# A change to a kernel

A Trainium2 kernel in raw Bass. Each change is traced through the code before it is run; then its result is given, and at the end why.

## The inputs

From the reference program:

~~~python
D_MODEL = 1024
BATCH = 1
SEQ = 512
DEPTH = 1
HEAD_DIM = 64
N_ATTN_HEADS = 8
ATTN_WIDTH = N_ATTN_HEADS * HEAD_DIM
N_SGU_GROUPS = 8
SGU_GROUP_DIM = 64
SGU_WIDTH = N_SGU_GROUPS * SGU_GROUP_DIM
MIX_WIDTH = ATTN_WIDTH + SGU_WIDTH
IN_WIDTH = 3 * ATTN_WIDTH + 2 * SGU_WIDTH
DILATION_PATTERNS = ((128, 1), (512, 4), (2048, 16))
SGU_CHUNK = 128
ROPE_THETA = 500000.0
ROT_DIM = HEAD_DIM // 4
N_GROUPS = 4
EXPERTS_PER_GROUP = 8
TOP_K = 2
EXPERT_FF = 256
LN_EPS = 1e-5
NEG_INF = -1e30
DEEPNORM_ALPHA = (2 * DEPTH) ** 0.25
DEEPNORM_BETA = (8 * DEPTH) ** -0.25
DEPTH_2 = 2
GRID_W = 64
CTX_LEN = 256
N_EVEN = (DEPTH_2 + 1) // 2
N_ODD = DEPTH_2 // 2
EPS = 1e-6
ROPE_BASE = 10000.0
CHUNK = 128
Q_BLOCK = 128
RET_HEADS = 8
RET_DK = 64
RET_DV = 64
RET_WIDTH = RET_HEADS * RET_DV
SSD_HEADS = 8
SSD_HEADDIM = 64
SSD_INNER = SSD_HEADS * SSD_HEADDIM
SSD_GROUPS = 2
SSD_STATE = 128
SSD_CONV = 5
CONV_CH = SSD_INNER + 2 * SSD_GROUPS * SSD_STATE
MLA_HEADS = 16
def setup_inputs(seed=0):
    out = dict(first_inputs(seed))
    for name, value in second_inputs(seed + 1).items():
        if name != "x":
            out[name + "_2"] = value
    return out
def setup_inputs(seed=0):
    import zlib
    import numpy as np
    out = dict(_drawn_inputs(seed))
    spreads = {}
    factors = {'sgu_ln_b': 7.937,
     'b_group': 8.0,
     'b_expert': 8.0,
     'ssd_conv_b_2': 6.224,
     'ssd_d_2': 8.0,
     'ssd_norm_w_2': 8.0,
     'ret_gn_w_2': 8.0,
     'mla_q_norm_w_2': 8.0,
     'mla_kv_norm_w_2': 8.0,
     'final_norm_w_2': 2.79}
    for name, (base, spread) in spreads.items():
        noise = np.random.default_rng([zlib.crc32(name.encode()), seed]).standard_normal(out[name].shape)
        drawn = base * np.exp(spread * noise) if base else spread * noise
        out[name] = jnp.asarray(drawn.astype(out[name].dtype))
    for name, factor in factors.items():
        out[name] = (out[name] * factor).astype(out[name].dtype)
    return out
~~~

## The kernel

This version passes the check below. Parts that the changes do not touch are left out, as marked.

~~~python
import numpy as np
import concourse.bass as bass
from concourse import mybir
P = 128
F32 = mybir.dt.float32
F32R = mybir.dt.float32r
I32 = mybir.dt.int32
U32 = mybir.dt.uint32
NTILE = 16
ALU = mybir.AluOpType
ACT = mybir.ActivationFunctionType
AX = mybir.AxisListType.X
# ... lines 13 to 15 left out
EPS1, EPS2 = 1e-5, 1e-6
# ... lines 17 to 47 left out
FOLLOWS = dict(
# ... lines 49 to 71 left out
    pT_dve=("masked", 32), q_pe_low=("conv", 8), h2=("h1", 4), result=("h2", 4), combined=("logit", 4), selected=("chosen", 1),
    token_ids=("selected", 1), conv_w=("wsp_m", 1), log_a=("conv_w", 1), cums_used=("log_a", 1), neg_cum=("cums_used", 1))
class Lane:
# ... lines 75 to 80 left out
    def settle(self):
        if self.last:
            self.wait_ge(*self.last)
    def up(self, ins, sig):
        sig = sig or self.own
        assert sig.before is None or self.raised[sig.before[0]] == sig.before[1]
        n = self.raised[sig.name] = self.raised.get(sig.name, 0) + 1
        self.last = (sig, n)
        return ins.then_inc(sig.sem, 1)
    def tt(self, dst, a, b, op, inc=None):
        return self.up(self.e.tensor_tensor(dst, a, b, op), inc)
    def ts(self, dst, a, s1, s2, op0, op1=None, inc=None):
        if op1 is None:
            return self.up(self.e.tensor_scalar(dst, a, s1, None, op0), inc)
        return self.up(self.e.tensor_scalar(dst, a, s1, s2, op0, op1), inc)
    def stt(self, dst, a, s, b, op0, op1, inc=None):
        return self.up(self.e.scalar_tensor_tensor(dst, a, s, b, op0, op1), inc)
    def red(self, dst, a, op, neg=False, inc=None):
        return self.up(self.e.tensor_reduce(dst, a, AX, op, negate=neg), inc)
    def recip(self, dst, a, inc=None):
        return self.up(self.e.reciprocal(dst, a), inc)
    def copy(self, dst, src, inc=None):
        return self.up(self.e.tensor_copy(dst, src), inc)
    def fn(self, dst, src, f, inc=None, **kw):
        return self.up(self.e.activation(dst, src, f, **kw), inc)
    def cast(self, dst, src, inc=None):
        return self.up(self.e.copy(dst, src), inc)
    def mul(self, dst, src, by, inc=None):
        return self.up(self.e.mul(dst, src, by), inc)
    def acc(self, out, pairs, inc=None):
# ... lines 111 to 114 left out
    def each(self, outs, inc=None):
# ... lines 116 to 148 left out
    def __init__(self, name, sem, base, before=None):
        self.name, self.sem, self.base, self.before = name, sem, base, before
# ... lines 151 to 171 left out
def program(nc, A, out):
    S = Sems(nc, FOLLOWS)
# ... lines 174 to 181 left out
    gate, sm = at("gate", 7792, 2048), at("sm", 9840, 292)
# ... lines 183 to 204 left out
    hl = H[:, 0:4096].rearrange("p (t d) -> p t d", t=4)
    ht = H[:, :].rearrange("p (t d) -> p t d", t=6)
    ss = sm[:, 280:292]
# ... lines 208 to 291 left out
    ffn_pieces(0)
    MLA = len(U)
    pieces512(W1[:, 0:512], lambda c: (S("cq_a"), 4))
    piece(W1[:, 512:768], (S("cq_b"), 4))
    piece(W1[:, 768:1024], (S("ckv"), 6))
    piece(W1[:, 1024:1056], (S("kpe"), 2))
    UQ = []
    for hf in range(2):
        UQ.append(len(U))
        for j in range(3):
            piece(wuq[256 * j:256 * j + 256, 768 * hf:768 * hf + 768], (S("k_nope" if j else "q_nope"), 4 * hf + 4))
        piece(wukv[:, 1024 * hf:1024 * hf + 1024], (S("k_nope"), 4 * hf + 4))
    MWO = len(U)
    WOH = [HI[:, 0:2048], HI[:, 2048:4096], H_r[:, 4096:6144], Xr[:, 2560:4608]]
    for c in range(2):
        for r in range(2):
            piece(A["mla_w_out_2"][0][512 * r:512 * r + 512, 512 * c:512 * c + 512], (S("outp1"), 4 * c + 4), WOH[2 * c + r], True)
    ffn_pieces(1)
    n_split, n_low, hi_had = 0, [0, 0], {}
    for n, u in enumerate(U):
        u["slot"], u["turn"] = n % 4, 16 * (n // 4 + 1)
        u["raw"] = ring[:, 2048 * (n % 4):2048 * (n % 4) + u["k"] * u["n"]]
        if u["hi"] is not None:
            n_split += 1
            u["ord"] = n_split
            n_low[u["pool"]] += 1
            u["low_ord"] = n_low[u["pool"]]
            u["low"] = rest[:, 2048 * (n % 4):2048 * (n % 4) + 2048]
            u["hi_free"] = hi_had.get(id(u["hi"]))
            hi_had[id(u["hi"])] = u["freed"]
    def cut(u, x):
        return x.rearrange("p (k n) -> p k n", k=u["k"])
    def fetch(s, n, *after):
        u = U[n]
        if n >= 4:
            s.wait_ge(*U[n - 4]["freed"])
        for x in after:
            s.wait_ge(*x)
        s.e.dma_start(cut(u, u["raw"]), u["src"].rearrange("(k p) n -> p k n", p=P)).then_inc(S(f"piece{u['slot']}").sem, 16)
    def landed(x, n):
        x.wait_ge(S(f"piece{U[n]['slot']}"), U[n]["turn"])
        return cut(U[n], U[n]["raw"])
    def high(a, n, *after):
        u = U[n]
        landed(a, n)
        if u["hi_free"]:
            a.wait_ge(*u["hi_free"])
        for x in after:
            a.wait_ge(*x)
        a.cast(u["hi"], u["raw"], inc=S("high"))
    def low(v, n):
        u = U[n]
        v.wait_ge(S("high"), u["ord"])
        v.tt(u["low"], u["raw"], u["hi"].bitcast(F32), ALU.subtract, inc=S("low"))
    def high_part(a, n, q):
        u, s_ = U[n], slice(512 * q, 512 * q + 512)
        landed(a, n)
        a.cast(u["hi"][:, s_], u["raw"][:, s_], inc=S("high") if q == 3 else None)
    def low_part(g, n, q):
        u, s_ = U[n], slice(512 * q, 512 * q + 512)
        g.wait_ge(S("high"), u["ord"])
        g.tt(u["low"][:, s_], u["raw"][:, s_], u["hi"][:, s_].bitcast(F32), ALU.subtract, inc=S("low_p") if q == 3 else None)
    def parts(p, n):
        p.wait_ge(S("low_p" if U[n]["pool"] else "low"), U[n]["low_ord"])
        return cut(U[n], U[n]["hi"]), cut(U[n], U[n]["low"])
    def ask(v):
        v.wait_ge(S("val"), v.raised[S("arg").name])
    def answer(a, dst, src, f, **kw):
        a.wait_ge(S("arg"), a.raised.get(S("val").name, 0) + 1)
        a.fn(dst, src, f, inc=S("val"), **kw)
    def count(x, name):
        return x.raised.get(S(name).name, 0)
    def rope(v, x, heads, width, r0, half, cs, sn, u, w, inc):
        xr = x.rearrange("p (h d) -> p h d", d=width)[:, :, r0:r0 + 2 * half].rearrange("p h (a f) -> p h a f", a=2)
        uu = u[:, 0:heads * 2 * half].rearrange("p (h a f) -> p h a f", a=2, f=half)
        ww = w[:, 0:heads * 2 * half].rearrange("p (h a f) -> p h a f", a=2, f=half)
        shape = [P, heads, 2, half]
        v.settle()
        v.tt(uu, xr, cs.unsqueeze(1).unsqueeze(1).to_broadcast(shape), ALU.mult)
        v.tt(ww, xr, sn.unsqueeze(1).unsqueeze(1).to_broadcast(shape), ALU.mult)
# ... lines 372 to 383 stand in the diff
        c.stt(x, x, mv[:, 0:1], g, ALU.subtract, ALU.mult)
        ask(v)
        v.recip(rs, rs)
        c.stt(x, x, rs, b, ALU.mult, ALU.add, inc=inc)
    def ln_act(a, scratch):
        answer(a, scratch[:, 14:15], scratch[:, 14:15], ACT.Sqrt)
    bcol = H[:, 4096:4192]
    early = [[gate[:, :], AT[:, 4096:6144]], [R[:, 8192:10240], MIX[:, 0:2048]]]
    def ada_fetch(s, c):
        s.wait_ge(S("ada_row"), c - 1)
        for r in range(2):
            s.e.dma_start(early[c % 2][r].rearrange("p (k n) -> p k n", k=4),
                          A["w_ada_2"][c // 12][512 * r:512 * r + 512, 512 * (c % 12):512 * (c % 12) + 512].rearrange("(k p) n -> p k n", p=P)).then_inc(
                S(f"ada_w{c % 2}").sem, 16)
    def ada_weights(p, c):
        if c < 16:
            p.wait_ge(S(f"ada_w{c % 2}"), 32 * (c // 2 + 1))
            return [x.rearrange("p (k n) -> p k n", k=4) for x in early[c % 2]]
        return [landed(p, ADA[c - 16] + r) for r in range(2)]
    arow, sel24 = H[:, 4224:4736], H[:, 5168:5200]
    cTv = H[:, 4736:5168].rearrange("p (k s) -> p k s", k=8)
    ada_bank = lambda l: 5 - l
    def ada_pe(p, c):
        if c < 24:
            w, b, q = ada_weights(p, c), ada_bank(c // 12), c % 12
            p.wait_ge(S("bcol"), 1)
            for i in range(2):
                for j in range(4):
                    k = 2 * j + i
                    ins = p.e.matmul(PS[32 * j:32 * j + 32, 512 * b:512 * b + 512], cTv[:, k, 22 - 2 * q:54 - 2 * q], w[k // 4][:, k % 4, :],
                                     start=q == 0 and i == 0, stop=q == 11 and i == 1)
            p.up(ins, S("ada_row"))
        if c in (12, 24):
            p.wait_ge(S("ada_copy"), c // 12)
            p.each([(bk(ada_bank(c // 12 - 1), 24, 24 * b), arow[:, 128 * b:128 * b + 128], sel24[:, 0:24]) for b in range(4)], S("ada_T"))
    def ada_act(a, c):
        if c in (11, 23):
            a.wait_ge(S("ada_row"), c + 1)
            a.wait_ge(S("ada_T"), c // 12)
            a.cast(arow, bk(ada_bank(c // 12)), inc=S("ada_copy"))
    def ada_dve(v, c):
        if c in (12, 24):
            l = c // 12 - 1
            cut4 = lambda x: x.rearrange("p (c b) -> p c b", b=4)
            v.wait_ge(S("ada_T"), l + 1)
            for b in range(4):
                v.tt(adav[l].rearrange("p (c b) s -> p c b s", b=4)[:, :, b, :], bk(ada_bank(l), 24, 24 * b).rearrange("p (c s) -> p c s", s=2),
                     cut4(bcol[:, 48 * l:48 * l + 48])[:, :, b].unsqueeze(2).to_broadcast([P, 12, 2]), ALU.add)
            v.settle()
            for q in (8, 32):
                v.ts(adav[l][:, q:q + 8, :], adav[l][:, q:q + 8, :], 1.0, None, ALU.add, inc=S("ada_add") if q == 32 else None)
    dl, dlw, dz, sA, sB, CU, ET = (sm[:, 66 + 16 * j:82 + 16 * j] for j in range(7))
    la, WW, la2, ET2 = sm[:, 192:208], sm[:, 208:224], sm[:, 264:272], sm[:, 272:280]
    cond = X[0:16, 0:128]
    xH, xL = (Z[:, a_:a_ + 4096].rearrange("p (k t) -> p k t", k=8) for Z, a_ in ((ATr, 0), (MIXr, 2048)))
    posi, posf = X[:, 0:4].bitcast(I32), X[:, 4:8]
    lnc = X[:, 4096:6144].rearrange("p (t s) -> p t s", t=4)
    wsp = X[:, 1024:2048].rearrange("p (g s) -> p g s", g=8)
    wspT = X[:, 2048:3072].rearrange("p (g t) -> p g t", g=8)
    bsp = X[:, 640:648]
    rows = X[:, 3072:4096]
    ang, kk, rr = X[:, 32:64], X[:, 64:96], X[:, 96:128]
    sin1, cos1 = X[:, 128:160], X[:, 160:192]
    ra, rb = X[:, 192:320], X[:, 320:448]
    def begin_sp(s):
        def tile(j):
            s.e.dma_start(hl[:, j, :], A["x"][0][128 * j:128 * j + 128, :]).then_inc(S(f"x_in{j}").sem, 16)
        s.e.dma_start(con[:, 0:128], A["con"][:, 0:128]).then_inc(S("ident").sem, 16)
        tile(0)
        fetch(s, 0)
        for j in range(1, 4):
            tile(j)
        fetch(s, 1)
        s.e.dma_start(con[:, 128:1338], A["con"][:, 128:1338]).then_inc(S("in").sem, 16)
        s.e.dma_start(dl, row(A["ret_decay_logit_2"][0].rearrange("a h -> (a h)"), 16)).then_inc(S("in").sem, 16)
        ada_fetch(s, 0)
    def begin_pe(p):
        p.wait_ge(S("ident"), 16)
        for q in range(8):
            j, b = q // 2, q % 2
# ... lines 464 to 469 left out
            p.turns([(bk((q + 1) % 8, 128, 128 * k), hl[:, j, 128 * (4 * b + k):128 * (4 * b + k) + 128]) for k in range(4)], ident, S("x_T"))
# ... lines 471 to 476 left out
        a.fn(cond, cond, ACT.Silu, inc=S("cond"))
# ... lines 478 to 539 left out
    LNS1 = X[:, 448:464]
# ... lines 541 to 600 left out
    def proj1_act(a):
        for n in range(10):
# ... lines 603 to 609 left out
            for t in range(4):
# ... lines 611 to 626 left out
                else:
                    a.fn(vst[:, t, :], bk(t), ACT.Gelu, inc=S("act1"))
                    ln_act(a, LNS1)
# ... lines 630 to 633 left out
    def proj1_dve(v):
# ... lines 635 to 641 left out
        for n in range(10):
# ... lines 643 to 651 left out
            for t in range(4):
# ... lines 653 to 661 left out
                elif n == 9:
                    v.wait_ge(S("act1"), 13 + t)
                    ln_dve(v, vst[:, t, :], 512, rows[:, 0:512], rows[:, 512:1024], EPS1, LNS1, S("vs_norm"))
# ... lines 665 to 678 left out
    ml = lambda n: (sm[:, 2 * (n % 8):2 * (n % 8) + 1], sm[:, 2 * (n % 8) + 1:2 * (n % 8) + 2])
    ADA_AT = [n for n in range(35) if n % 8 in (4, 6)]
    ml1 = lambda n: (sm[:, 2 * (n % 16):2 * (n % 16) + 1], sm[:, 2 * (n % 16) + 1:2 * (n % 16) + 2])
    l8 = [sm[:, 16 * j:16 * j + 16].rearrange("p (n c) -> p n c", c=2)[:, :, 1] for j in range(2)]
    inv8 = [sm[:, 32 + 8 * j:40 + 8 * j] for j in range(2)]
# ... lines 684 to 785 left out
    lnr = X[:, 1024:5120]
# ... lines 787 to 790 left out
    def out1_sp(s):
# ... lines 792 to 794 left out
        for j, nm in enumerate(("ln1_g", "ln1_b")):
            s.e.dma_start(lnr[:, 1024 * j:1024 * j + 1024], row(A[nm][0], 1024)).then_inc(S("in3").sem, 16)
# ... lines 797 to 801 left out
    def out1_pe(p):
# ... lines 803 to 807 left out
        def turn(t):
            p.wait_ge(S("h1"), t + 1)
            for b in range(2):
                p.wait_ge(S("h1_T_copy"), 2 * t + b - 1)
                p.turns([(bk(5 + b, 128, 128 * j), hl[:, t, 128 * (4 * b + j):128 * (4 * b + j) + 128]) for j in range(4)],
                        ident, S("h1_T"))
        def logits(t):
            p.wait_ge(S("h1_T_copy"), 2 * t + 2)
            p.wait_ge(S("logit"), t - 1)
            p.wait_ge(S("in3"), 144)
            p.acc(bk(3 + t % 2, 36), [(hT[:, k, 128 * t:128 * t + 128], wr[:, k, :]) for k in range(8)], inc=S("logit_m"))
        def half(g, r):
            c, t = g // 4, g % 4
            if r == 0:
                p.wait_ge(S("added1"), g - 2)
            wh, wl = parts(p, W_O + 2 * c + r)
            for k in range(4 * r, 4 * r + 4):
                p.wait_ge(S("m_low"), k + 1)
                ts_ = slice(128 * t, 128 * t + 128)
                for i, (x, w) in enumerate(three([(mH[k][:, ts_], mL[:, k, ts_])], [(wh[:, k % 4, :], wl[:, k % 4, :])])):
                    ins = p.e.matmul(bk(g % 3), x, w, start=k == 0 and i == 0, stop=k == 7 and i == 2)
            if r:
                p.up(ins, S("out1"))
        for g in range(3):
            half(g, 0)
        for c in range(2):
            for t in range(4):
                g = 4 * c + t
                if g == 2:
                    p.wait_ge(S("ada_add"), 2)
                    p.turns([(PS[0:16, 512 * 7 + 128 * j:512 * 7 + 128 * j + 128], adav[l][:, 8 * m:8 * m + 8, :].rearrange("p c s -> p (c s)"))
                             for j, (l, m) in enumerate(GATES)], ident, S("gate_T"))
                if g >= 3:
                    half(g, 0)
                half(g, 1)
                if c and t >= 2:
                    logits(t - 2)
                if c and t:
                    turn(t - 1)
        logits(2)
        keep_busy(p, 7, 7)
        turn(3)
        keep_busy(p, 7, 3)
        logits(3)
        keep_busy(p, 7, 22)
    def out1_act(a):
        high(a, W_O)
        m_high(a, 3)
        high(a, W_O + 1)
        for k in range(4):
            a.wait_ge(S("mix_T"), k + 1)
            a.cast(mH[4 + k], bk(MIXB[k]), inc=S("mix_T_copy"))
        high(a, W_O + 2)
        high(a, W_O + 3)
        def copies(t):
            for b in range(2):
                a.wait_ge(S("h1_T"), 2 * t + b + 1)
                a.cast(hT[:, 4 * b:4 * b + 4, 128 * t:128 * t + 128], bk(5 + b).rearrange("p (k t) -> p k t", k=4), inc=S("h1_T_copy"))
        a.wait_ge(S("gate_T"), 1)
        a.cast(grow, PS[0:16, 512 * 7:512 * 8], inc=S("gate_copy"))
        for t in range(4):
            if t:
                copies(t - 1)
            ln_act(a, LNS1)
        copies(3)
    def out1_dve(v):
        def logit(t):
            v.wait_ge(S("logit_m"), t + 1)
            v.tt(lg[:, t, :], bk(3 + t % 2, 36), br, ALU.add, inc=S("logit"))
        low(v, W_O)
        m_low(v, 3)
        ada_dve(v, 24)
        low(v, W_O + 1)
        for k in range(4):
            v.wait_ge(S("mix_T_copy"), k + 1)
            v.tt(mL[:, 4 + k, :], bk(MIXB[k]), mH[4 + k].bitcast(F32), ALU.subtract, inc=S("m_low"))
        v.wait_ge(S("in3"), 144)
        for c in range(2):
            for t in range(4):
                g = 4 * c + t
                if g in (1, 2):
                    low(v, W_O + 1 + g)
# ... lines 890 to 897 stand in the diff
        logit(3)
    GATES = [(l, m) for l in range(2) for m in (2, 5)]
    grow = H[0:16, 4224:4736]
    def gates_kept(g):
        g.wait_ge(S("gate_copy"), 1)
        for j, lm in enumerate(GATES):
            for s_ in range(2):
                g.e.dma_start(gd[lm][s_, :].rearrange("(k p) -> k p", p=P),
                              grow[s_:16:2, 128 * j:128 * j + 128]).then_inc(S("gate_kept").sem, 16)
    def gates_rows(g, l, m, n):
        g.wait_ge(S("gate_kept"), 128)
        for s_ in range(n):
            g.e.dma_start(gv[l][m][:, s_, :], row(gd[l, m][s_, :], D)).then_inc(S(f"gate{l}{m}").sem, 16)
    def out1_pool(g):
        gates_kept(g)
        for t in range(4):
            g.wait_ge(S("h1"), t + 1)
            g.e.dma_start(h1d[128 * t:128 * t + 128, :], hl[:, t, :]).then_inc(S("h1_kept").sem, 16)
    wgu_all = A["w_gate_up"][0].rearrange("g e (p k) n -> (g e) p k n", p=P)
    wd_all = A["w_down"][0].rearrange("g e (p k) n -> (g e) p k n", p=P)
    eji = sm[:, 0:64].bitcast(I32)
    idx = sm[:, 224:256].bitcast(U32)
    tidx, didx = idx[:, 0:16], idx[:, 16:32]
    rt0 = X[:, 5264:6144]
    gm, ge, oh, ky, km, ps = (rt0[:, 16 * j:16 * j + 16] for j in range(6))
    w1c, w2c, dd = km[:, 8:12], km[:, 12:16], gm[:, 12:16]
    A1, A2, AS = (MIX[:, 128 * j:128 * j + 128] for j in range(3))
    AS5 = MIX[:, 256:416]
    v32 = lambda a: a.rearrange("p (t n) -> p t n", t=4)
    at_row = MIX[:, 960:1984].rearrange("p (n i) -> p n i", n=8)
    of_tile = rt0[:, 448:704].rearrange("p (n j c) -> p n j c", n=8, j=2)
    sel = [(MIX[:, 960 + 128 * n:1088 + 128 * n], rt0[:, 448 + 32 * n:480 + 32 * n]) for n in range(8)]
    def route_pe(p):
        p.wait_ge(S("chosen"), 1)
        tile = lambda q, n: v32(AS)[:, q, :].unsqueeze(1).to_broadcast([P, n, 32])
        p.e.matmul(bk(0, 160), C["U"], AS5, start=True, stop=False)
        for q in range(4):
            ins = p.e.matmul(bk(0, 160).rearrange("p (t n) -> p t n", t=5)[:, q + 1:5, :], ones, tile(q, 4 - q),
                             start=False, stop=q == 3)
        p.up(ins, S("ranks"))
        keep_busy(p, 7, 38)
        p.wait_ge(S("selected"), 1)
        p.acc(bk(1, 32), sel, inc=S("row_ids"))
        keep_busy(p, 7, 22)
    def route_act(a):
        answer(a, ge, ge, ACT.Exp)
        answer(a, dd, dd, ACT.Exp)
    def route_dve(v):
        gl = lg[:, :, 0:4]
        el = lg[:, :, 4:36].rearrange("p t (g e) -> p t g e", g=4)
        v4 = lambda a: a.rearrange("p (t g) -> p t g", t=4)
        v8 = lambda a: a.rearrange("p (t e) -> p t e", t=4)
        v4d = lambda a: a.rearrange("p (t g e) -> p t g e", t=4, g=4)
        b4 = lambda a, n: a.unsqueeze(2).to_broadcast([P, 4, n])
        c = Chain(v)
        c.red(gm[:, 0:4], gl, ALU.max)
        c.tt(v4(oh), gl, b4(gm[:, 0:4], 4), ALU.is_equal)
        c.tt(v4(ky), v4(oh), C["rank4"].unsqueeze(1).to_broadcast([P, 4, 4]), ALU.mult)
        c.red(km[:, 0:4], v4(ky), ALU.max)
        c.tt(v4(oh), v4(ky), b4(km[:, 0:4], 4), ALU.is_equal)
        es, e1, o1, o2, kk8, e2 = (rt0[:, 96 + 32 * j:128 + 32 * j] for j in range(6))
        big = rt0[:, 320:448]
        bv = big.rearrange("p (t g e) -> p t g e", t=4, g=4)
        ohb = v4(oh).unsqueeze(3).to_broadcast([P, 4, 4, 8])
        c.tt(bv, el, ohb, ALU.mult)
        c.red(v8(es), big.rearrange("p (t g e) -> p t e g", t=4, g=4), ALU.add)
        m1, m2 = gm[:, 4:8], gm[:, 8:12]
        def first_of(dst, src, m):
            c.tt(v8(dst), v8(src), b4(m, 8), ALU.is_equal)
            c.tt(v8(kk8), v8(dst), C["rank8"].unsqueeze(1).to_broadcast([P, 4, 8]), ALU.mult)
            c.red(km[:, 4:8], v8(kk8), ALU.max)
            c.tt(v8(dst), v8(kk8), b4(km[:, 4:8], 8), ALU.is_equal)
        c.red(m1, v8(es), ALU.max)
        first_of(o1, es, m1)
        c.stt(e2, o1, -3e38, es, ALU.mult, ALU.add)
        c.red(m2, v8(e2), ALU.max)
        first_of(o2, e2, m2)
        v.wait_ge(S("logit_m"), 4)
        v.up(v.e.memset(AS5[:, 128:160], 0.0), None)
        c.tt(v4d(A1), ohb, v8(o1).unsqueeze(2).to_broadcast([P, 4, 4, 8]), ALU.mult)
        c.tt(v4d(A2), ohb, v8(o2).unsqueeze(2).to_broadcast([P, 4, 4, 8]), ALU.mult)
        c.tt(AS, A1, A2, ALU.add, inc=S("chosen"))
# ... lines 980 to 999 left out
        incl, before, taken = pad[1][:, 0, 16:48], pad[1][:, 0, 15:47], pad[1][:, 1, 16:48]
# ... lines 1001 to 1043 left out
        v.ts(idx, bk(1, 32), 4096.0, None, ALU.add, inc=S("token_ids"))
# ... lines 1045 to 1054 left out
        c.tt(dd, m2, m1, ALU.subtract, inc=S("arg"))
# ... lines 1056 to 1080 left out
    SLOTS = [(Z[:, a_:a_ + 2048], (S(w_), n)) for Z, a_, w_, n in (
        (ring, 0, "out1", 8), (R, 6144, "o", 4), (R, 2048, "out1", 8), (HIw, 0, "out1", 4), (HIw, 2048, "out1", 4),
        (X, 3072, "masked", 32), (X, 1024, "h1", 4), (gate, 0, "out1", 8), (ring, 2048, "out1", 8), (ring, 4096, "out1", 4),
# ... lines 1084 to 1089 left out
    before = lambda m: m - AHEAD if m < AHEAD + 9 else m - NS
# ... lines 1091 to 1110 left out
    def experts_sp(s):
# ... lines 1112 to 1116 left out
        for j, nm in enumerate(("ln2_g", "ln2_b")):
            s.e.dma_start(lnr[:, 2048 + 1024 * j:3072 + 1024 * j], row(A[nm][0], 1024)).then_inc(S("in4").sem, 16)
# ... lines 1119 to 1153 left out
        def up(j, third):
            g, b = j // 2, 2 + j % 2
            p.wait_ge(*(spill_ready if j % 2 else home_ready)(g, third))
            for k in range(4):
                for c in range(4):
                    ins = p.e.matmul(PS[32 * c:32 * c + 32, 512 * b:512 * b + 512], hgT[j % 2][:, 4 * third + k, 32 * c:32 * c + 32],
                                     expert_slot(g, third, c)[:, k, :], start=third == 0 and k == 0, stop=third == 1 and k == 3)
            p.up(ins, S("up"))
# ... lines 1162 to 1217 left out
    def experts_act(a):
        def scaled():
            a.wait_ge(S("h1_kept"), 64)
            for t in range(4):
                a.mul(hl[:, t, :], hl[:, t, :], ALPHA, inc=S("scaled"))
# ... lines 1223 to 1244 left out
        a.fn(sm[:, 64:65], ones[:, 0:1], ACT.Silu)
# ... lines 1246 to 1469 left out
    def qkv_act(a):
# ... lines 1471 to 1488 left out
        def keep(t):
            a.wait_ge(S("h2"), t + 1)
            a.e.dma_start(hd[128 * t:128 * t + 128, :], hl[:, t, :]).then_inc(S(f"h2_kept{t}").sem, 16)
# ... lines 1492 to 1550 left out
    def qkv_dve(v):
        g2, b2 = lnr[:, 2048:3072], lnr[:, 3072:4096]
        stat, mv, rs = LNS2[:, 0:12], LNS2[:, 12:14], LNS2[:, 14:15]
        c = Chain(v)
        def combine(t):
            x, (ca, cb) = hl[:, t, :], cmb[2 * (t % 2):2 * (t % 2) + 2]
# ... lines 1557 to 1561 left out
            for j in range(2):
                v.up(v.e.bn_stats(stat[:, 6 * j:6 * j + 6], x[:, 512 * j:512 * j + 512]), None)
            v.settle()
            v.up(v.e.bn_aggr(mv, stat), None)
            c.ts(rs, mv[:, 1:2], EPS1, None, ALU.add, inc=S("arg"))
        def norm(t):
            x = hl[:, t, :]
# ... lines 1569 to 1588 left out
        m8 = sm[:, 256:264]
# ... lines 1590 to 1631 left out
    sel32 = sm[:, 224:256]
# ... lines 1633 to 1685 left out
    later, sooner, left = X[:, 4472:4600], X[:, 6016:6144], sm[:, 64:192]
# ... lines 1687 to 1691 left out
        c.tt(u, x, u, ALU.min, inc=S("arg"))
        ask(v)
        c.ts(w, u, 1.0, None, ALU.add, inc=S("arg"))
# ... lines 1695 to 1719 left out
        c.ts(ET2, la2, 128.0, None, ALU.mult, inc=S("arg"))
# ... lines 1721 to 1725 left out
        a.fn(ET2, ET2, ACT.Exp, inc=S("val"))
# ... lines 1727 to 1964 left out
    def conv_act(a):
        a.wait_ge(S("params"), 144)
        a.fn(ea, alog, ACT.Exp, inc=S("exp_a"))
        softplus_act(a, X[:, 5632:5728], X[:, 5728:5824], sm[:, 32:128])
# ... lines 1969 to 2005 left out
    def conv_dve(v):
        v.wait_ge(S("exp_a"), 1)
        c = Chain(v)
        softplus_dve(v, fl(dt), 96, X[:, 5632:5728], X[:, 5728:5824], sm[:, 32:128], sm[:, 128:224])
# ... lines 2010 to 2326 left out
    def back_pool(g):
# ... lines 2328 to 2330 left out
        for t in range(4):
            g.wait_ge(S(f"h2_kept{t}"), 16)
            g.e.dma_start(hl[:, t, :], hd[128 * t:128 * t + 128, :]).then_inc(S("back").sem, 16)
# ... lines 2334 to 2480 left out
    def ffn_dve(v, l, end):
# ... lines 2482 to 2492 left out
        for c in range(2):
            for t in range(nt):
                g = nt * c + t
                x = ADDX[l][g % 2]
                hv = ht[:, t, 512 * c:512 * c + 512]
# ... lines 2498 to 2505 left out
                v.tt(hv, hv, x, ALU.add, inc=S(f"res_add{l}"))
# ... lines 2507 to 3281 left out
~~~

## The check

Each version is built for the chip and then run in the instruction-level simulator with its race detector on. The run must end, and the outputs must be finite and agree with the reference within bounds. A version can fail by a data race, a semaphore race, a deadlock, NaN or inf, wrong values, a read of memory that it has not written, or a refusal by the build. The simulator fills memory that was never written with NaN and refuses most reads of bytes that still belong to an earlier tile.

## Change 1, to the kernel above

~~~diff
--- before.py
+++ after.py
@@ -372,12 +372,15 @@
         v.settle()
         v.tt(xr[:, :, 0, :], uu[:, :, 0, :], ww[:, :, 1, :], ALU.subtract)
         v.tt(xr[:, :, 1, :], uu[:, :, 1, :], ww[:, :, 0, :], ALU.add, inc=inc)
-    def ln_dve(v, x, n, g, b, eps, scratch, inc):
+    def ln_dve(v, x, n, g, b, eps, scratch, inc, stats=None):
         stat, mv, rs = scratch[:, 0:12], scratch[:, 12:14], scratch[:, 14:15]
         c = Chain(v)
         v.settle()
+        if stats is not None:
+            stat = stats
         for j in range(n // 512):
-            v.up(v.e.bn_stats(stat[:, 6 * j:6 * j + 6], x[:, 512 * j:512 * j + 512]), None)
+            if stats is None or j:
+                v.up(v.e.bn_stats(stat[:, 6 * j:6 * j + 6], x[:, 512 * j:512 * j + 512]), None)
         v.settle()
         v.up(v.e.bn_aggr(mv, stat[:, 0:6 * (n // 512)]), None)
         c.ts(rs, mv[:, 1:2], eps, None, ALU.add, inc=S("arg"))
@@ -890,8 +893,12 @@
                 hv = hl[:, t, 512 * c:512 * c + 512]
                 v.wait_ge(S("out1"), g + 1)
                 v.stt(hv, hv, ALPHA, bk(g % 3), ALU.mult, ALU.add, inc=S("added1"))
+                halves = sm[:, 12 * t:12 * t + 12]
                 if c:
-                    ln_dve(v, hl[:, t, :], 1024, lnr[:, 0:1024], lnr[:, 1024:2048], EPS1, LNS1, S("h1"))
+                    ln_dve(v, hl[:, t, :], 1024, lnr[:, 0:1024], lnr[:, 1024:2048], EPS1, LNS1, S("h1"), halves)
+                else:
+                    v.settle()
+                    v.up(v.e.bn_stats(halves[:, 0:6], hv), None)
                     if t >= 2:
                         logit(t - 2)
         logit(2)
~~~

### Trace

**Step 1. The hunks in order.**
- Hunk 1, signature: `ln_dve` gains `stats=None`.
- Hunk 1, body: when `stats` is given, `stat` becomes that view in place of `scratch[:, 0:12]`, and the `bn_stats` for j = 0 is skipped. `mv` and `rs` stay in `scratch`. The semaphore "arg" is untouched.
- Hunk 2, `out1_dve`: `halves = sm[:, 12 * t:12 * t + 12]` is defined for each t, covering sm columns 0 to 47.
- Hunk 2, `if c:` arm: `ln_dve` receives `halves`.
- Hunk 2, new `else:` arm: `v.settle()`, then a `bn_stats` of `hv` into `halves[:, 0:6]`.
- - Hunk 2, context: the line `if t >= 2:` keeps its indentation of twenty columns, with `logit(t - 2)` under it, but the `else:` at sixteen columns now stands above them. The semaphores involved are "logit_m" and "logit", and the banks are 3 and 4.

**Step 2. Does the other caller of `ln_dve` still work?**
`proj1_dve` passes eight arguments after `v`'s position is counted, ending with `LNS1, S("vs_norm")`, so `stats` is None. Then `stat` is `scratch[:, 0:12]` and `if stats is None or j:` is true for every j. With n = 512 the loop runs once, as before. That caller is unchanged.

**Step 3. Are the statistics the right ones?**
For c = 0 and tile t, `hv` is `hl[:, t, 0:512]`. The `stt` has just written it, and `v.settle()` waits on the count of that instruction, "added1". The `bn_stats` therefore reads settled values, which matters because the Trainium skill, in its VectorE page, says that queue order alone does not make a same-engine read after write safe. For c = 1 the j = 1 call reads `x[:, 512:1024]` and writes `stat[:, 6:12]`. The aggregate reads `stat[:, 0:12]`, which is `halves`. Columns 0 to 5 come from the c = 0 pass over the same elements, and nothing rewrites the first half in between. The arithmetic holds, and the operands are fp32 in SBUF with a legal shape: 512 elements in, 6 out.

**Step 4. Who else holds sm columns 0 to 47?**
`ml1`, `l8` and `inv8` name sm columns 0 to 47 for the attention phase. `eji` names 0 to 63 in the routing phase, after this one. The lane waits on `S("out1")` before the first `bn_stats`. An "out1" count needs all eight "m_low" pieces, which follow the mixing results. The last attention readers of `inv8` are in left-out lines, so their order is not shown here. The data path suggests that they come earlier, and no printed line contradicts it. The tile slices 0:12, 12:24, 24:36 and 36:48 do not overlap one another.

**Step 5. Which arm owns `logit(t - 2)` now?**
Before the change the text was:
`if c:` / `ln_dve(...)` / `if t >= 2:` / `logit(t - 2)`.
The logit calls thus ran at c = 1, t = 2 and t = 3. After the change Python binds the same lines to the nearest block at that depth, which is the `else:` suite. The calls now run at c = 0:
- c = 0, t = 0 (g = 0): `stt`, `bn_stats`, no logit.
- c = 0, t = 1 (g = 1): `low(v, W_O + 2)`, `stt`, `bn_stats`, no logit.
- c = 0, t = 2 (g = 2): `low(v, W_O + 3)`, `stt` raising added1 to 3, `bn_stats`, then `logit(0)`.
- c = 0, t = 3 would run `logit(1)`.
- c = 1: `ln_dve` only.
After the loops come `logit(2)` and `logit(3)`. The total is still four "logit" counts, so the assertion for `combined=("logit", 4)` in `up` is still met and this does not stop the build.

**Step 6. Can `logit(0)` proceed at g = 2?**
Its first line is `v.wait_ge(S("logit_m"), t + 1)`, that is logit_m at least 1. The only printed raise is in `out1_pe`: `p.acc(bk(3 + t % 2, 36), ..., inc=S("logit_m"))` inside `logits(t)`. Within the loop that is called under `if c and t >= 2`, so first at g = 6. Inside it stands `p.wait_ge(S("h1_T_copy"), 2 * t + 2)`, two copies for t = 0. Each copy comes from `copies(0)` on ScalarE, which waits for "h1_T". That is raised by `turn(0)` on PE, which opens with `p.wait_ge(S("h1"), t + 1)`, that is h1 at least 1.
"h1" is raised only by the last instruction of `ln_dve` at c = 1, t = 0 (g = 4). VectorE must pass g = 2 to reach it, and it is held at `logit(0)`.

**Step 7. How far do the other engines run?**
On PE, `half(0..2, 0)` runs first. At g = 0, 1 and 2 come `half(g, 1)` and the gate turns. At g = 3, `half(3, 0)` needs added1 of 1. At g = 4 it needs 2, and at g = 5 it needs 3, all of which VectorE has given. `low` of pieces W_O + 2 and W_O + 3 was issued before the block, so `parts` passes too. At g = 5, where c = 1 and t = 1, `turn(0)` waits for h1 of 1 and PE stops.
On ScalarE, `copies` is reached only after `ln_act(a, LNS1)` for t = 0, which waits on "arg". VectorE raises that inside the same unreached `ln_dve`, so ScalarE stops there.
The Pool lane waits in `out1_pool` for h1 of 1. No party outside the cycle raises h1 or logit_m for it.

**Step 8. Could the wait be met by some earlier count?**
`Sems` lets a name continue the semaphore of another from a base, as `FOLLOWS` shows, and a following name starts at the preceding name's full count. No printed entry gives "logit_m" a raise before `logits(0)`. `up` counts by name, and the only named raise is that one. The wait stays closed.

**Step 9. Weighing.**
The statistics carried over in sm are computed correctly. The sm reuse against attention leftovers is at most a possibility hidden in omitted lines. The moved `logit` calls form a cycle that does not depend on timing: VectorE at `logit(0)` waits for logit_m, PE needs h1 before it raises that, and h1 comes from VectorE later in its own stream. This is met on every schedule, so the forecast is a run that stops in the out1 phase with VectorE, PE, ScalarE and Pool all waiting.

Verdict before the run: it deadlocks (chance of passing: 2 in 100).

### Result

The version deadlocked.

~~~text
DeadlockException: Deadlock detected!
simulate(): machine quiescent with 64 timeline(s) still parked — deadlock:
  core 0 I-12730: parked on SemWait { wait: SyncWait { sync_type: semaphore, id: 221, ant_name: Some("s_arg"), wait_mode: sem_ge_imm, wait_value: Some(10), wait_reg: None }, receive_overhead_ns: 8 }
  core 0 I-1448: parked on SemWait { wait: SyncWait { sync_type: semaphore, id: 114, ant_name: Some("s_h1"), wait_mode: sem_ge_imm, wait_value: Some(1), wait_reg: None }, receive_overhead_ns: 29 }
[cut]
~~~

## Trying a fix

Steps 5 to 7 found it: "s_arg" at 10 fits ScalarE's `ln_act`, "s_h1" at 1 `turn(0)` or `out1_pool`; the rest of the message is cut. The repair must put `logit(t - 2)` back under `if c:`, where "h1" precedes it, and keep the early statistics.

~~~diff
--- before.py
+++ after.py
@@ -897,9 +897,9 @@
                 if c:
                     ln_dve(v, hl[:, t, :], 1024, lnr[:, 0:1024], lnr[:, 1024:2048], EPS1, LNS1, S("h1"), halves)
+                    if t >= 2:
+                        logit(t - 2)
                 else:
                     v.settle()
                     v.up(v.e.bn_stats(halves[:, 0:6], hv), None)
-                    if t >= 2:
-                        logit(t - 2)
         logit(2)
         logit(3)
~~~

`logit(0)` now follows the third `ln_dve`, so `turn(0)` and `logits(0)` can proceed, and the order of waits is that of the passing version. What remains is the reuse of sm columns 0 to 47: an attention reader or a value still live in left-out lines could give a data race or wrong values. The mixing results likely order those readers before "out1", and `eji` comes later, so a pass is favoured. Chance of passing: 86 in 100.

The patched version passed the check.

The run confirms that the deadlock is gone and that the check met no fault from the use of sm columns 0 to 47; the order of the left-out attention readers, a guess in the forecast, stays unprinted, and the patched version was not run on a chip. The patch cures the fault and keeps the whole statistics change. "The order of waits is that of the passing version" omits the new `v.settle()` at c = 0.

## Why change 1 failed

The rule follows from how a wait works: it must not stand, in its own stream, ahead of an increment that the raiser of its semaphore needs first. Before the change `if c:` kept it, since `logit(t - 2)` came after the `ln_dve` that raises "h1" for tile t.

The same waits would hang the kernel on a chip too: the Trainium skill's page on debugging hangs lists an unsatisfiable set of semaphore waits as a usual cause of a hang.

The trace in hindsight. The forecast before the run was right. Step 5, with the rebinding of the `logit` lines, and steps 6 and 7, with the wait chain and the stops of the other engines, decided it and hold.

Step 4 rested on left-out lines for the last attention readers of sm columns 0 to 47. The patched version keeps that reuse and passed with the race detector on, which settles the doubt for this check. Step 8 rested on the printed part of `FOLLOWS`; the deadlock agrees with it.

To carry over. When an edit, such as an inserted `else:`, changes which block the following lines belong to, check which arm now owns them. Trace every moved wait back through the increments that the raiser of its semaphore needs first, and see that none of them stands after the wait in the waiting stream.
